# A change to a kernel

A Trainium2 kernel in raw Bass. Each change is traced through the code before it is run; then its result is given, and at the end why.

## The inputs

From the reference program:

~~~python
D_MODEL = 1024
BATCH = 1
SEQ = 256
DEPTH = 1
MIX_WIDTH = D_MODEL
PLE_DIM = 256
DA_WIDTH = MIX_WIDTH // 2
DA_HEADS = 4
DA_V_DIM = DA_WIDTH // DA_HEADS
DA_HEAD_DIM = DA_V_DIM // 2
ROT_DIM = DA_HEAD_DIM // 4
ROPE_THETA = 500000.0
Q_BLOCK = 128
HG_WIDTH = MIX_WIDTH - DA_WIDTH
HG_HEADS = 4
HG_KEY_DIM = HG_WIDTH // HG_HEADS
HG_VAL_DIM = HG_WIDTH // HG_HEADS
CHUNK = 64
D_FF = 2816
CONV_WIDTH = 3
EPS = 1e-6
IN_SPLIT_SIZES = (
    DA_HEADS * 2 * DA_HEAD_DIM,
    DA_HEADS * 2 * DA_HEAD_DIM,
    DA_HEADS * DA_V_DIM,
    HG_HEADS * HG_KEY_DIM,
    HG_HEADS * HG_KEY_DIM,
    HG_HEADS * HG_KEY_DIM,
    HG_HEADS * HG_VAL_DIM,
    HG_HEADS * HG_VAL_DIM,
)
IN_COLS = sum(IN_SPLIT_SIZES)
IN_SPLIT_POINTS = tuple(int(c) for c in np.cumsum(IN_SPLIT_SIZES)[:-1])
HEAD_DIM = 64
FOX_HEADS = 8
DSA_HEADS = 8
IDX_HEADS = 8
IDX_DIM = 32
TOPK_MAX = 256
ROPE_FRACTION = 4
N_SUBLAYERS = 3
NORM_EPS = 1e-6
FOX_WIDTH = FOX_HEADS * HEAD_DIM
def setup_inputs(seed=0):
    out = dict(first_inputs(seed))
    for name, value in second_inputs(seed + 1).items():
        if name != "x":
            out[name + "_2"] = value
    return out
def setup_inputs(seed=0):
    import zlib
    import numpy as np
    out = dict(_drawn_inputs(seed))
    spreads = {}
    factors = {'lam_q1': 8.0,
     'lam_k2': 2.871,
     'hg_lb_gamma': 3.599,
     'hg_norm_g': 2.838,
     'ffn_conv_b': 5.91,
     'norm_ple_g': 7.328,
     'ada_b_2': 3.561,
     'norm_g_2': 4.03,
     'fox_f_bias_2': 64.0,
     'fox_qk_g_2': 8.0,
     'dsa_qk_g_2': 8.0}
    for name, (base, spread) in spreads.items():
        noise = np.random.default_rng([zlib.crc32(name.encode()), seed]).standard_normal(out[name].shape)
        drawn = base * np.exp(spread * noise) if base else spread * noise
        out[name] = jnp.asarray(drawn.astype(out[name].dtype))
    for name, factor in factors.items():
        out[name] = (out[name] * factor).astype(out[name].dtype)
    return out
~~~

## The kernel

This version passes the check below. Parts that the changes do not touch are left out, as marked.

~~~python
from contextlib import ExitStack
import numpy as np
import concourse.bass as bass
from concourse import mybir
ALU = mybir.AluOpType
ACT = mybir.ActivationFunctionType
F32 = mybir.dt.float32
F32R = mybir.dt.float32r
I32 = mybir.dt.int32
BF16 = mybir.dt.bfloat16
AXX = mybir.AxisListType.X
P = 128
S = 256
TT = S // P
D = 1024
KT = D // P
# ... lines 17 to 29 left out
IN1, OUT1, FFN1, PLE, PGATE = 0, 16, 20, 53, 54
# ... lines 31 to 45 left out
NORM_AT = [j for j, (what, c) in enumerate(IN2_COLS) if what in ("fq", "fk", "dq") or (what, c) == ("misc", 0)]
# ... lines 47 to 63 left out
LEVELS = [128, 64, 32, 16, 8, 4, 2]
CONST = [("ident", 128), ("mean64", 128), ("causal", 256),
         ("admit", 256), ("levels", 128 * (len(LEVELS) - 1)), ("freq", 2), ("sel", 4), ("fold", 32)]
CONST_AT, CONST_N = offsets(CONST)
def constants():
# ... lines 69 to 81 left out
    for t in range(4):
        part("sel")[:, t] = p % 32 == 2 * t + 1 - p // 64
# ... lines 84 to 92 left out
def two_blocks(nc, A, out):
    with ExitStack() as ctx:
# ... lines 95 to 99 left out
        def sem(name):
            if name not in sems:
                sems[name] = ctx.enter_context(nc.semaphore(name))
            return sems[name]
# ... lines 104 to 127 left out
        nb = sb("nb", [KT, S])
# ... lines 129 to 144 left out
                if len(shape) == 4:
                    return v.rearrange("p (a b c d) -> p a b c d", b=shape[1], c=shape[2], d=shape[3])
                return v
            return take
# ... lines 149 to 155 stand in the diff
        accv = psA[:, :, :].rearrange("p a (b c) -> p (a b) c", b=2)
        def acc(o):
            return psA[:, o % 4, S * (o // 4):S * (o // 4) + S]
        def cst(name, n=None):
            at = CONST_AT[name]
            return con[:, at:at + (n or dict(CONST)[name])]
        ident = cst("ident")
        mean64 = cst("mean64")
# ... lines 164 to 167 left out
        eps, zero, one, nlam = (small[:, i:i + 1] for i in range(4))
# ... lines 169 to 221 left out
        fq2, dqT = take(KT, S), take(4, S)
# ... lines 223 to 226 left out
        Fc = take(S)
# ... lines 228 to 230 left out
        lgs = [m_w[0][:, 0:S], m_w[1][:, 0:S], m_p[0][:, 0:S]]
# ... lines 232 to 235 left out
        ikb = ksum
        nb_flat = nb[:, :, :].rearrange("p a b -> p (a b)")
        relu = [nb_flat[:, 512 * (i % 4):512 * (i % 4) + 512] for i in range(6)]
        fk2 = gbS
        mcT = nb[:, 4, :]
        Fone = nb[:, 5, :]
# ... lines 242 to 248 left out
        def _(sp):
# ... lines 250 to 377 left out
            for g in range(4):
                t, half = g // 2, slice(512 * (g % 2), 512 * (g % 2) + 512)
# ... lines 380 to 391 left out
        def _(act):
            a_ = nc.scalar
            def hi(b, i=0):
                if isinstance(i, int) and b + 3 * i >= CHUNKS:
                    return
                assert b != HI_POOL
                act.wait_ge(sem(f"raw{b % 3}"), raw_count(b, i))
                if b >= RING:
                    act.wait_ge(sem("wt_used"), b - 2 + 3 * i)
                a_.copy(whi[b % 3][:, :], raw[b % 3][:, :]).then_inc(sem("hi_ready"), 1)
# ... lines 402 to 407 left out
            def norm(m, need, shift, meanwhile=None, first=0):
                if m != 1 and m != 5:
                    a_.preload_act_table_set("natural_log_exp_and_others")
# ... lines 411 to 423 left out
                                  bias=shift(k)).then_inc(sem("hhi_ready"), 1)
# ... lines 425 to 433 left out
            norm(0, lambda k: k // 2 + 1, lambda k: zero, lambda: hi(0))
            hi(2)
# ... lines 436 to 438 left out
            a_.copy(pTh[:, :, :], psA[:, 3, :].rearrange("p (k s) -> p k s", k=2)).then_inc(sem("p_hi"), 1)
# ... lines 440 to 445 left out
            def place(n):
                act.wait_ge(sem("lev_mm"), n + 1)
                for t in range(TT):
                    src = psA[:, 2 * (n % 2) + t, :].rearrange("p (h s) -> p h s", h=4)
                    tq = 1 - t if n == 0 else t
                    ins = a_.copy(AT[:, t, :, P * tq:P * tq + P], src)
                ins.then_inc(sem("lev_placed"), 1)
            def log_keys(heads):
                act.wait_ge(sem("ksum_ready"), heads[-1] // 4 + 1)
# ... lines 455 to 461 stand in the diff
                two = bank.rearrange("p (a s) -> p a s", a=2)
                if j in LEVEL_AT:
                    level_exp(LEVEL_AT.index(j))
                if j != 12:
                    act.wait_ge(sem("wt_used"), IN1 + j + 1)
# ... lines 467 to 477 left out
                    a_.copy(kT[:, half:half + 2, :], two).then_inc(sem("in1_read_act"), 1)
                elif j == 13:
                    for t in range(2):
# ... lines 481 to 492 stand in the diff
                    a_.activation(gT, gT, ACT.Silu).then_inc(sem("g_ready"), 1)
                    a_.activation(condT, colB("c", 0, 8), ACT.Silu).then_inc(sem("cond_ready"), 1)
                    act.wait_ge(sem("reduced"), 1)
# ... lines 496 to 500 left out
                    a_.preload_act_table_set("natural_log_exp_and_others")
                    a_.activation(lamt[:, 2:4], lamt[:, 0:2], ACT.Exp).then_inc(sem("lam_exp"), 1)
                if j in LEVEL_AT[1:3]:
                    place(LEVEL_AT.index(j) - 1)
            hg_src = [psA[:, 2 + h, :].rearrange("p (a s) -> p a s", a=2) for h in range(2)]
# ... lines 506 to 522 left out
            def da_exp(n):
# ... lines 524 to 526 left out
                for m in range(2):
                    a_.activation(da_p[n % 3][:, m, :], psX[:, 2 + n % 2, 256 * m:256 * m + 256], ACT.Exp,
                                  bias=da_s[:, 2 * n + m:2 * n + m + 1], scale=1.0,
                                  accum_out=da_s[:, 32 + 2 * n + m:33 + 2 * n + m]).then_inc(sem("da_exp"), 1)
            def da_copy(n):
# ... lines 532 to 535 left out
                a_.copy(da_w[h % 2][:, :, P * qt:P * qt + P],
                        psA[:, n % 2, 0:256].rearrange("p (k q) -> p k q", k=2)).then_inc(sem("da_wt"), 1)
            da_exp(0)
            hi(IN1 + 16)
            da_exp(1)
            act.wait_ge(sem("wt_used"), IN1 + 16)
            for t in range(2):
                a_.copy(dvt[:, t, :], psX[:, t, :]).then_inc(sem("in1_read_act"), 1)
            hi(IN1 + 17)
# ... lines 545 to 548 left out
            norm_root("hg", lambda half: psX[:, half, :])
# ... lines 550 to 554 left out
            hi(OUT1 + 2)
# ... lines 556 to 562 left out
            norm_root("da", lambda half: psA[:, half, :])
            norm_hi("da", 0)
            for j in range(1, 4):
                hi(OUT1 + j + 2)
                squares(1, range(2 * j - 2, 2 * j), need_pairs(X_OUT1))
            def gate_rows():
                for half in range(2):
                    act.wait_ge(sem("gate_rows"), half + 1)
                    a_.copy(grow[:, 512 * half:512 * half + 512], psX[:, 2 + half, :]).then_inc(sem("gate_rows_set"), 1)
            def ffn(b, f, before_last=None):
# ... lines 573 to 582 left out
                def step(i):
                    hi(b + 5, i)
                    act.wait_ge(sem("actf_ready"), FSTEP * f + i + 1)
                    gate(i + 1)
                    if isinstance(i, int):
                        hidden_hi(i + 1, 2)
                        hi(b + 6, i)
                        hi(b + 7, i)
                        return
                    hi(b + 6, i)
                    hi(b + 7, i)
                    act.wait_ge(sem("wt_used"), b + 5 + 3 * i)
                    hidden_hi(i + 1)
                hi(b + 2)
# ... lines 597 to 599 left out
                hi(b + 3)
                hi(b + 4)
# ... lines 602 to 611 left out
            hi(PLE + 2)
            for j in range(4):
                hi(PGATE + j + 2)
# ... lines 615 to 628 left out
            ffn(FFN2, 1)
            norm(4, lambda k: X_FFN2 + k + 1, lambda k: modT[:, 24 + k:25 + k])
            def head_rms(n):
                w = 256 if IN2_COLS[NORM_AT[n]][0] == "misc" else 512
# ... lines 633 to 639 stand in the diff
            def evict(j):
                what, c0 = IN2_COLS[j]
                act.wait_ge(sem("wt_used"), IN2 + j + 1)
                bank = psX[:, (j % 3 if j < FOX else (j - FOX) % 2), :]
                two = bank.rearrange("p (a s) -> p a s", a=2)
                if j in NORM_AT:
                    w = 256 if what == "misc" else 512
                    if j:
                        act.wait_ge(sem("m_mean"), NORM_AT.index(j))
# ... lines 649 to 651 left out
                    if what == "dq":
                        half = 2 * (NORM_AT.index(j) - 5)
# ... lines 654 to 663 left out
            for j in range(FOX):
                hi(IN2 + j + 2)
                if j - 1 in NORM_AT:
                    head_rms(NORM_AT.index(j - 1))
                evict(j)
                if j == 3:
                    act.wait_ge(sem("mc_tr"), 1)
# ... lines 671 to 677 stand in the diff
                    a_.activation(lgs[1][0:8, :], lgs[1][0:8, :], ACT.Exp, scale=-1.0).then_inc(sem("ff_act"), 1)
                    act.wait_ge(sem("ff_act"), 2)
                    a_.activation(lgs[1][0:8, :], lgs[1][0:8, :], ACT.Ln, bias=one[0:8, :]).then_inc(sem("ff_act"), 1)
            def head_exp(tag, h):
# ... lines 682 to 695 left out
            def heads_out(tag, base, c):
                act.wait_ge(sem(f"{tag}_pv"), 4 * c + 4)
                dst = slice(4 * base + 2 * c, 4 * base + 2 * c + 2)
                a_.copy(oh[:, dst, :], psA[:, 2 + c, :].rearrange("p (a s) -> p a s", a=2)).then_inc(sem(f"{tag}_ohi"), 1)
# ... lines 700 to 705 left out
            for h in range(8):
                hi(IN2 + FOX + h + 2)
# ... lines 708 to 726 left out
            hi(IN2 + 18)
            head_exp("dsa", 1)
            for h in range(8):
# ... lines 730 to 732 left out
                if h == 1:
                    evict(16)
                    hi(BRANCH)
                if h == 4:
                    evict(17)
                    hi(BRANCH + 1)
# ... lines 739 to 742 left out
            hi(BRANCH + 2)
            act.wait_ge(sem("in2_read_act"), len(ACT_READS))
            for c in range(2):
                if c:
                    hi(BRANCH + 3)
                a_.activation(gaS[:, 4 * c:4 * c + 4, :], gaS[:, 4 * c:4 * c + 4, :], ACT.Sigmoid)
                a_.activation(gbS[:, 4 * c:4 * c + 4, :], gbS[:, 4 * c:4 * c + 4, :], ACT.Sigmoid).then_inc(sem("gb_ready"), 1)
            a_.preload_act_table_set("natural_log_exp_and_others")
            for c in range(2):
                if c:
                    hi(BRANCH + 4)
                    hi(BRANCH + 5)
# ... lines 755 to 765 left out
            for t in range(TT):
                a_.copy(xrow[:, t, :], psA[:, 2 * t:2 * t + 2, :].rearrange("p a b -> p (a b)")).then_inc(sem("x_rows_set"), 1)
            ffn(FFN3, 2, gate_rows)
        @block.vector
        def _(dve):
            v_ = nc.vector
            chain = [0, 0, 0]
            def link(ins):
                chain[0] += 1
                ins.then_inc(sem("dve_link"), 1)
                dve.wait_ge(sem("dve_link"), chain[0] + chain[1] * chain[2])
            def lo(b, i=0):
                if isinstance(i, int) and b + 3 * i >= CHUNKS:
                    return
                if b == HI_POOL:
                    dve.wait_ge(sem("hi_pool"), 1)
                else:
                    dve.wait_ge(sem("hi_ready"), b + 3 * i + (1 if b < HI_POOL else 0))
                v_.tensor_tensor(wlo[b % 3][:, :], raw[b % 3][:, :], whi[b % 3][:, :].bitcast(F32),
                                 ALU.subtract).then_inc(sem("lo_ready"), 1)
# ... lines 786 to 791 left out
            def norm(m, gain, shift, between=None):
                dve.wait_ge(sem("root_ready"), m + 1)
                def low(k):
                    dve.wait_ge(sem("hhi_ready"), KT * m + k + 1)
                    v_.scalar_tensor_tensor(hl[:, k, :], nb[:, k, :], shift(k), hh[:, k, :].bitcast(F32),
                                            ALU.add, ALU.subtract).then_inc(sem("hlo_ready"), 1)
# ... lines 798 to 831 left out
            v_.tensor_tensor(ge[:, :, 0, :], gm[:, :, 0, :], mx, ALU.subtract)
            v_.tensor_tensor(ge[:, :, 1, :], gm[:, :, 1, :], mx, ALU.subtract).then_inc(sem("gam_ready"), 1)
# ... lines 834 to 836 left out
            link(v_.tensor_tensor(mx, ge[:, :, 0, :], ge[:, :, 1, :], ALU.add))
# ... lines 838 to 840 left out
            v_.tensor_scalar(omlb, lb, -1.0, 1.0, ALU.mult, ALU.add).then_inc(sem("lb_ready"), 1)
            dve.wait_ge(sem("p_hi"), 1)
            v_.tensor_tensor(pTl[:, :, :], psA[:, 3, :].rearrange("p (k s) -> p k s", k=2), pTh[:, :, :].bitcast(F32),
                             ALU.subtract).then_inc(sem("p_lo"), 1)
            def angles(part):
# ... lines 846 to 849 left out
                if part == 0:
                    dve.wait_ge(sem("pos_loaded"), 128)
                    dve.wait_ge(sem("con_loaded"), 16)
                    freq = cst("freq")
# ... lines 854 to 857 left out
                elif part == 1:
                    link(v_.tensor_scalar(kr, ang, float(1 / (2 * np.pi)), magic, ALU.mult, ALU.add))
                    link(v_.tensor_scalar(kr, kr, -magic, None, ALU.add))
                elif part == 2:
                    link(v_.scalar_tensor_tensor(red, kr, -c1, ang, ALU.mult, ALU.add))
                    link(v_.scalar_tensor_tensor(red, kr, -c2, red, ALU.mult, ALU.add))
                else:
                    link(v_.scalar_tensor_tensor(red, kr, -c3, red, ALU.mult, ALU.add))
# ... lines 866 to 874 left out
            def diffs(n):
                if n >= 2:
                    dve.wait_ge(sem("lev_mm"), n - 1)
                if n == 0:
                    Q, K = qk_of(n)
                    tot_b = Eb[:, :, 0, 128:129].broadcast_to([P, 4, P])
                    tot_f = Ef[:, :, 0, 128:129].broadcast_to([P, 4, P])
                    v_.tensor_copy(Q[:, :, 1, :], Ef[:, :, 1, 1:129])
                    v_.tensor_tensor(Q[:, :, 0, :], tot_b, Eb[:, :, 0, 0:128], ALU.subtract)
                    v_.tensor_tensor(K[:, :, 0, :], tot_f, kf[:, :, 0, :], ALU.subtract)
# ... lines 885 to 893 left out
                mf = f0[:, :, :, H:H + 1].broadcast_to([P, 8, nb_, H])
                mb = b0[:, :, :, H:H + 1].broadcast_to([P, 8, nb_, H])
                v_.tensor_tensor(q[:, :, :, H:B], f1[:, :, :, H:B], mf, ALU.subtract)
                fk, bk = (x.rearrange("p r (b s) -> p r b s", s=B) for x in (kfr, kbr))
                v_.tensor_tensor(k[:, :, :, 0:H], mf, fk[:, :, :, 0:H], ALU.subtract)
                v_.tensor_tensor(q[:, :, :, 0:H], mb, b0[:, :, :, 0:H], ALU.subtract)
                v_.tensor_tensor(k[:, :, :, H:B], bk[:, :, :, H:B], mb, ALU.subtract).then_inc(sem("lev_diff"), 1)
            def scaled(n):
                dve.wait_ge(sem("lev_exp"), n + 1)
                qf = qk[n % 2][:, 0, :]
                v_.tensor_tensor(qf, qf, hqT.rearrange("p h s -> p (h s)"), ALU.mult).then_inc(sem("lev_qk"), 1)
            def place(n):
                dve.wait_ge(sem("lev_mm"), n + 1)
                dve.wait_ge(sem("lev_placed"), n)
                for t in range(TT):
                    src = psA[:, 2 * (n % 2) + t, :].rearrange("p (h s) -> p h s", h=4)
                    m = cst("levels")[:, (n - 2) * P:(n - 1) * P] if n <= 7 else ident
                    m = m.bitcast(I32).unsqueeze(1).broadcast_to([P, 4, P])
                    ins = v_.copy_predicated(AT[:, t, :, P * t:P * t + P], m, src)
# ... lines 913 to 921 stand in the diff
                c = trig[:, table, 0, :]
                s = trig[:, table, 1, :]
                if width == 2:
                    c, s = (v.unsqueeze(1).broadcast_to([P, 2, S]) for v in (c, s))
# ... lines 926 to 928 left out
                return v_.tensor_tensor(x, x, tmp, ALU.add)
            def rotate(n):
                x = (qT, kT)[n % 2][:, 2 * (n // 2):2 * (n // 2) + 2, :]
                dve.wait_ge(sem("in1_read_act"), (9, 11, 10, 12)[n])
                if n:
# ... lines 934 to 940 stand in the diff
                if j == 2:
                    angles(3)
                    for i in range(2):
                        v_.tensor_tensor_reduce(lamp[:, i, :], lamr[:, 2 * i, :], lamr[:, 2 * i + 1, :], 1.0, 0.0,
                                                ALU.mult, ALU.add, lamt[:, i:i + 1]).then_inc(sem("lam_ready"), 1)
# ... lines 946 to 951 left out
                if j == 3:
                    dve.wait_ge(sem("in1_read_act"), 4)
                    dve.wait_ge(sem("ksum_ready"), 1)
                    for h in range(4):
                        ins = v_.scalar_tensor_tensor(ksum[:, h, :], kin[:, 4 + h, :], omlb[:, 4 + h:5 + h], ksum[:, h, :],
                                                      ALU.mult, ALU.add)
                    ins.then_inc(sem("ksum_ready"), 1)
                if j == 4:
                    for d in range(8):
                        dve.wait_ge(sem("lf_ready"), d + 1)
                        for t in range(TT):
                            ins = v_.tensor_tensor_scan(E[:, d, t, 1:129], ones[:, :], lf[:, d, P * t:P * t + P], 0.0,
                                                        ALU.mult, ALU.add)
# ... lines 965 to 970 stand in the diff
                if j == 9:
                    dve.wait_ge(sem("act_set"), 3)
                    dve.wait_ge(sem("lam_exp"), 1)
                    v_.scalar_tensor_tensor(nlam, lamt[:, 3:4], -LAMBDA_INIT, lamt[:, 2:3], ALU.add,
# ... lines 975 to 982 stand in the diff
                v_.tensor_reduce(da_s[:, 2 * n:2 * n + 2], sc, AXX, ALU.max, negate=True).then_inc(sem("da_max"), 1)
            def da_diag(n):
                dve.wait_ge(sem("da_exp"), 2 * n + 2)
# ... lines 986 to 991 left out
            hg_src = [psA[:, 2 + h, :].rearrange("p (a s) -> p a s", a=2) for h in range(2)]
            def norm_scale(tag, half, gain, silu):
                hs = slice(2 * half, 2 * half + 2)
# ... lines 995 to 1000 left out
                ins.then_inc(sem(f"{tag}_of"), 1)
            def norm_lo(tag, half, step):
                dve.wait_ge(sem(f"{tag}_ohi"), half + 1)
# ... lines 1004 to 1014 stand in the diff
            da_max(2)
            lo(IN1 + 17)
            da_diag(2)
# ... lines 1018 to 1026 left out
            lo(OUT1 + 2)
# ... lines 1028 to 1035 left out
            for j in range(4):
                if j:
                    lo(OUT1 + j + 2)
                if j < 3:
                    dve.wait_ge(sem("wt_used"), OUT1 + j + 1)
                    x = xT[:, 2 * j:2 * j + 2, :]
                    v_.tensor_tensor(x, x, psW[:, j % 3, :].rearrange("p (a s) -> p a s", a=2), ALU.add).then_inc(sem("x_ready"), 1)
            dve.wait_ge(sem("out1_half"), 1)
            v_.tensor_tensor(xT[:, 6, :], xT[:, 6, :], psW[:, 0, 0:S], ALU.add).then_inc(sem("x_ready"), 1)
            dve.wait_ge(sem("wt_used"), OUT1 + 4)
            v_.tensor_tensor(xT[:, 7, :], xT[:, 7, :], psW[:, 1, 0:S], ALU.add).then_inc(sem("x_ready"), 1)
            gatep = psW[:, 0, :].rearrange("p (a s) -> p a s", a=2)
            upp = psW[:, 1, :].rearrange("p (a s) -> p a s", a=2)
            def conv(f, nb_, i, first):
# ... lines 1050 to 1052 left out
                for t in range(2):
# ... lines 1054 to 1058 left out
                    link(v_.tensor_scalar(ft, gatep[:, t, :], tap(1), tap(3), ALU.mult, ALU.add))
                    link(v_.scalar_tensor_tensor(ft[:, 1:S], gatep[:, t, 0:S - 1], tap(0), ft[:, 1:S], ALU.mult, ALU.add))
                    ins = v_.scalar_tensor_tensor(ft[:, 0:S - 1], gatep[:, t, 1:S], tap(2), ft[:, 0:S - 1], ALU.mult, ALU.add)
                ins.then_inc(sem("conv_ready"), 1)
            def ada_piece(u, r=0, ks=KT, group=None):
# ... lines 1064 to 1069 left out
                for k in range(ks):
# ... lines 1071 to 1073 left out
                    else:
                        ins = v_.scalar_tensor_tensor(acc, w[:, k, :], c, acc, ALU.mult, ALU.add)
# ... lines 1076 to 1078 left out
                if r or ks == KT:
# ... lines 1080 to 1084 left out
                    v_.tensor_reduce(dst, ada_t[:, 0:n].rearrange("p (b k) -> p b k", k=32), AXX, ALU.add).then_inc(sem("ada_part"), 1)
# ... lines 1086 to 1091 left out
            def hidden_lo(f, i, first, q=0):
                dve.wait_ge(sem("fhi_ready"), FSTEP * f + 1 + i + first)
                dve.wait_ge(sem("actf_ready"), FSTEP * f + 1 + i + first)
                v_.tensor_tensor(ol[:, q:q + 2, :], f_a, oh[:, q:q + 2, :].bitcast(F32), ALU.subtract).then_inc(sem("flo_ready"), 1)
# ... lines 1096 to 1121 left out
            def rows_out():
                dve.wait_ge(sem("gate_rows_set"), 2)
                dve.wait_ge(sem("x_rows_set"), 2)
                for g in range(4):
# ... lines 1126 to 1129 left out
                    v_.tensor_tensor(y, y, part_sum[:, g, :], ALU.add).then_inc(sem("out_ready"), 1)
            def ffn(b, f, gate):
# ... lines 1132 to 1163 left out
                for k in range(KT):
# ... lines 1165 to 1168 left out
                    if gate is None:
                        ins = v_.tensor_tensor(xT[:, k, :], xT[:, k, :], acc(k), ALU.add)
                    else:
                        ins = v_.scalar_tensor_tensor(xT[:, k, :], acc(k), gate(k), xT[:, k, :], ALU.mult, ALU.add)
                    ins.then_inc(sem("x_ready"), 1)
                lo(b + 34)
# ... lines 1175 to 1177 left out
            lo(PLE + 2)
# ... lines 1179 to 1182 left out
            link(v_.tensor_scalar(gain_s, gain_s, eps, 1.0 / D, ALU.add, ALU.mult))
            for k in range(KT):
                v_.tensor_scalar(gsq[:, k, :], ones[:, :], gain_s[:, k:k + 1], None, ALU.mult).then_inc(sem("gsq_ready"), 1)
            for j in range(4):
                lo(PGATE + j + 2)
                dve.wait_ge(sem("pg_sig"), j + 1)
                dve.wait_ge(sem("wt_used"), PLE + 1)
                if j == 3:
                    for t in range(2):
# ... lines 1192 to 1194 left out
                        v_.tensor_tensor(xT[:, 6 + t, :], xT[:, 6 + t, :], sg, ALU.add).then_inc(sem("x_ready"), 1)
                    break
                v = slice(2 * j, 2 * j + 2)
                sg = f_s[:, j % 2, :].rearrange("p (a s) -> p a s", a=2)
                link(v_.tensor_tensor(sg, sg, accv[:, v, :], ALU.mult))
                v_.tensor_tensor(xT[:, v, :], xT[:, v, :], sg, ALU.add).then_inc(sem("x_ready"), 1)
# ... lines 1201 to 1207 left out
            def normed(n):
                what = IN2_COLS[NORM_AT[n]][0]
                w = 256 if what == "misc" else 512
                dve.wait_ge(sem("m_root"), n + 1)
                gain = {"fq": foxg_q, "fk": colB("foxg", 1), "dq": dsag_q, "misc": colB("dsag", 1)}[what]
                if what in ("fq", "fk"):
                    x = (fq2 if what == "fq" else fk2)[:, 4 * (n // 3):4 * (n // 3) + 4, :].rearrange("p (a b) s -> p a b s", b=2)
                    src, rt = (v.rearrange("p (a s) -> p a s", a=2) for v in (psW[:, NORM_AT[n] % 3, :], m_rt))
                    for half in range(2):
                        r = slice(64 * half, 64 * half + 64)
                        ins = v_.scalar_tensor_tensor(x[r, :, half, :], src[r], gain[r], rt[r], ALU.mult, ALU.mult)
                    ins.then_inc(sem("in2_read_dve"), 1)
                    return
                if what == "dq":
                    dst = dqT[:, 2 * n - 10:2 * n - 8, :].rearrange("p a s -> p (a s)")
                    src = dst
                else:
                    dst = dkT
                    src = psW[:, NORM_AT[n] % 3, 0:w]
                v_.scalar_tensor_tensor(dst, src, gain, m_rt[:, 0:w], ALU.mult, ALU.mult).then_inc(sem("in2_read_dve"), 1)
            def rotate_pairs(n):
                x, table = ((ikT, 2), (dkT, 1), (iqT, 2), (dqT[:, 0:2, :], 1), (dqT[:, 2:4, :], 1))[n]
                if n:
                    dve.wait_ge(sem("rot2_done"), n)
                if n == 0:
                    dve.wait_ge(sem("misc_act"), 1)
                if n == 1:
                    dve.wait_ge(sem("in2_read_dve"), 3)
                if n == 2:
                    dve.wait_ge(sem("in2_read_act"), ACT_READS.index(FOX - 1) + 1)
                if n > 2:
                    dve.wait_ge(sem("in2_read_dve"), n + 3)
                two = n >= 2
                rotary(x, table, 2 if two else 1,
                       m_xn.rearrange("p (a s) -> p a s", a=2) if two else m_xn[:, 0:S]).then_inc(sem("rot2_done"), 1)
            def spread_keys():
                dve.wait_ge(sem("rot2_done"), 1)
                for t in range(4):
# ... lines 1246 to 1285 stand in the diff
                    dve.wait_ge(sem(f"{tag}_pt"), h - 2)
                elif tag == "dsa":
                    dve.wait_ge(sem("fox_pt"), h + 6)
                bank, m = SC_BANK[h % 2], m_p[(h + M_P[tag]) % 3]
                for qt in range(2):
# ... lines 1291 to 1293 left out
                    link(v_.tensor_tensor_reduce(v, s, b, 1.0, -3e38, ALU.add, ALU.max, m_s[:, c:c + 1]))
# ... lines 1295 to 1305 left out
            def out_lo(tag, base, c):
                dve.wait_ge(sem(f"{tag}_ohi"), c + 1)
                dst = slice(4 * base + 2 * c, 4 * base + 2 * c + 2)
                v_.tensor_tensor(ol[:, dst, :], psA[:, 2 + c, :].rearrange("p (a s) -> p a s", a=2),
                                 oh[:, dst, :].bitcast(F32), ALU.subtract).then_inc(sem(f"{tag}_olo"), 1)
            causal = cst("causal")
            def index_sum(qt, i):
# ... lines 1313 to 1315 left out
                for m in range(n):
# ... lines 1317 to 1319 left out
                    else:
                        link(v_.scalar_tensor_tensor(sc, r, g, sc, ALU.mult, ALU.add))
            def admitted(qt):
                d = (sc0, sc1[:, P:2 * P])[qt]
                v_.tensor_tensor(d, d, cst("admit")[:, P:2 * P], ALU.add).then_inc(sem("ix_sum"), 1)
# ... lines 1325 to 1329 left out
                    link(v_.match_replace(sc, top8, sc, PICKED))
            def picked(qt):
                sc = (sc0, sc1)[qt]
                link(v_.tensor_scalar(sc, sc, 0.5 * PICKED, BIG, ALU.is_gt, ALU.mult))
# ... lines 1334 to 1345 stand in the diff
                    index_sum(0, 0)
                if h == 2:
                    admitted(0)
# ... lines 1349 to 1351 left out
                if h == 4:
                    rotate_pairs(3)
                if h == 5:
                    pick(1, 2)
                if h == 6:
                    rotate_pairs(4)
# ... lines 1358 to 1364 left out
                if h in (2, 3):
                    dve.wait_ge(sem("in2_read_act"), ACT_READS.index(FOX + h - 1) + 1)
                    normed(3 + h)
# ... lines 1368 to 1384 left out
            lo(IN2 + 18)
            head_max("dsa", 1, sc0, sc1)
            out_lo("fox", 0, 1)
            for h in range(8):
# ... lines 1389 to 1392 left out
                if h == 2:
                    lo(BRANCH)
                if h == 5:
                    lo(BRANCH + 1)
                    out_lo("dsa", 1, 0)
            out_lo("dsa", 1, 1)
            for c in range(2):
                lo(BRANCH + 2 * c + 2)
                lo(BRANCH + 2 * c + 3)
                dve.wait_ge(sem("wt_used"), BRANCH + 2 * c + 2)
                for t in range(2):
# ... lines 1404 to 1406 left out
                    ya, yb = ((psX if c else psA)[:, i + t, :].rearrange("p (a s) -> p a s", a=2) for i in (0, 2))
# ... lines 1408 to 1413 left out
                    v_.tensor_tensor(mg, ga, gb, ALU.add).then_inc(sem("mg_ready"), 1)
                    dve.wait_ge(sem("mg_hi"), 2 * c + t + 1)
                    dve.wait_ge(sem("mg_ready"), 2 * c + t + 1)
                    v_.tensor_tensor(hl[:, k:k + 2, :], mg, hh[:, k:k + 2, :].bitcast(F32),
                                     ALU.subtract).then_inc(sem("mg_lo"), 1)
            for j in range(4):
                lo(OUT2 + j + 2)
# ... lines 1421 to 1424 left out
                for t in range(2):
# ... lines 1426 to 1429 left out
                    v_.scalar_tensor_tensor(xT[:, k, :], y, modT[:, 40 + k:41 + k],
                                            xT[:, k, :], ALU.mult, ALU.add).then_inc(sem("x_ready"), 1)
# ... lines 1432 to 1434 left out
        def _(pe):
# ... lines 1436 to 1454 left out
            def gemm_pair(b, banks, m, warm=0, between=None):
# ... lines 1456 to 1462 left out
                            pe.wait_ge(sem("hhi_ready"), KT * m + k + 1)
# ... lines 1464 to 1469 left out
                for n in range(2):
                    wh = kview(whi[(b + n) % 3], KT)
                    for k in range(KT):
                        if n == 0:
                            pe.wait_ge(sem("hlo_ready"), KT * m + k + 1)
# ... lines 1475 to 1540 left out
            nlev = len(LEVELS) + 2
# ... lines 1542 to 1619 left out
            gemm_tok512(IN1 + 14, psX[:, 1, :], 0, 1).then_inc(sem("wt_used"), 1)
# ... lines 1621 to 1625 left out
            gemm_tok512(IN1 + 15, psX[:, 1, :], 1, 1).then_inc(sem("wt_used"), 1)
            scores(1, 1)
            pe.wait_ge(sem("lev_placed"), nlev)
# ... lines 1629 to 1692 left out
            def ffn(b, f, m, acc_free):
# ... lines 1694 to 1716 left out
                if f == 2:
                    pe.wait_ge(sem("gate_diag"), KT)
                    for half in range(2):
                        pe.matmul(psX[:, 2 + half, :], ones[:, :], gdiag[:, half, :], start=True, stop=True).then_inc(sem("gate_rows"), 1)
# ... lines 1721 to 1776 left out
            def read_done(j):
                if j in ACT_READS:
                    pe.wait_ge(sem("in2_read_act"), ACT_READS.index(j) + 1)
                else:
                    pe.wait_ge(sem("in2_read_dve"), NORM_AT.index(j) + 1)
            gemm_pair(IN2, [psW[:, 0, :], psW[:, 1, :]], 4, 0)
            head_mean(0)
            for j in range(2, FOX):
                what, c0 = IN2_COLS[j]
                if j >= 3:
                    read_done(j - 3)
# ... lines 1788 to 1793 left out
                if j - 1 in NORM_AT:
                    head_mean(NORM_AT.index(j - 1))
# ... lines 1796 to 1801 left out
            def head_scores(tag, score, h):
                if h >= 2:
                    pe.wait_ge(sem(f"{tag}_max"), 2 * (h - 2) + 2)
                score(h, SC_BANK[h % 2]).then_inc(sem(f"{tag}_sc"), 1)
# ... lines 1806 to 1815 left out
            def head_pv(tag, v_of, h):
                pe.wait_ge(sem(f"{tag}_wt"), h + 1)
                w = m_w[h % 2]
                rows = slice(64 * (h % 2), 64 * (h % 2) + 64)
                t = h // 2
                dst = psA[rows, 2 + t // 2, 256 * (t % 2):256 * (t % 2) + 256]
# ... lines 1822 to 1824 left out
            def fox_score(h, bank):
                for qt in range(2):
                    w = P * (qt + 1)
                    ins = pe.matmul(bank[:, P * qt:P * qt + w], fq2[:, h, P * qt:P * qt + P], fk2[:, h, 0:w], start=(qt == 0),
# ... lines 1829 to 1832 left out
            def dsa_score(h, bank):
                r = slice(64 * (h % 2), 64 * (h % 2) + 64)
# ... lines 1835 to 1841 left out
            def beside(g, t):
                b = IN2 + FOX + g
                if t == 0:
                    read_done(FOX + g - 2)
                ins = (tok_half if g == 0 else gemm_half)(b, psX[:, g % 2, 256 * t:256 * t + 256], t)
                if t:
                    ins.then_inc(sem("wt_used"), 1)
            def dots(i):
# ... lines 1850 to 1857 left out
                if i < 2:
                    q, k = iqT[:, i, 0:P], ikb[:, :, 0:P]
                else:
                    q, k = iqT[:, (i - 2) // 2, P:2 * P], ikb[:, 2 * (i % 2):2 * (i % 2) + 2, :]
                pe.matmul(psS[:, 0:512].rearrange("p (a k) -> p a k", k=P if i < 2 else S), q, k, start=True,
# ... lines 1863 to 1872 stand in the diff
                    dots(1)
                if h in (2, 3):
                    pe.wait_ge(sem("ix_relu"), h + 1)
# ... lines 1876 to 1905 left out
            def branch(j, outs):
# ... lines 1907 to 1909 left out
                for o in outs:
                    for k in range(4):
                        ins = mm3((psX if c else psA)[:, 2 * br + o // 2, 256 * (o % 2):256 * (o % 2) + 256], (b, 4),
# ... lines 1913 to 1922 left out
            read_done(FOX + 10)
            for j in (2, 3):
                branch(j, range(4))
            def merged(j, pairs):
                if pairs[0] == 0:
                    have(OUT2 + j)
                for q in pairs:
                    pe.wait_ge(sem("mg_lo"), q + 1)
                    for k in (2 * q, 2 * q + 1):
                        for t in range(2):
                            ins = mm3(psA[:, j, 256 * t:256 * t + 256], (OUT2 + j, KT), lambda w: w[:, k, P * t:P * t + P],
# ... lines 1934 to 1939 left out
            gemm(OUT2 + 2, psA[:, 2, :], hh, hl)
            gemm_halves(OUT2 + 3, psX[:, 0:2, 0:S], hh, hl, "out2_half", lambda t: None, lambda: means(5, range(4)))
            means(5, range(4, KT))
            pe.wait_ge(sem("x_ready"), X_OUT2 + KT)
            for t in range(TT):
                for k in range(KT):
                    ins = pe.transpose(psA[:, 2 * t + k // 4, P * (k % 4):P * (k % 4) + P],
# ... lines 1947 to 1969 left out
~~~

## The check

Each version is built for the chip and then run in the instruction-level simulator with its race detector on. The run must end, and the outputs must be finite and agree with the reference within bounds. A version can fail by a data race, a semaphore race, a deadlock, NaN or inf, wrong values, a read of memory that it has not written, or a refusal by the build. The simulator fills memory that was never written with NaN and refuses most reads of bytes that still belong to an earlier tile. The race detector takes semaphore waits and drains, with what follows from them, as order. Queue order serves between TensorE's matmuls and transposes, except in the row-tile case below; on another engine it does not order a compute instruction's write after an earlier compute instruction's read, whatever the distance. It also counts as data races, when nothing orders them, two engines on one PSUM bank and 32-partition quadrant, reads included; two matmuls from different row tiles of one tiling mode into one bank and quadrant; and two Pool instructions in which different Q7 cores both read or both write the same 16 partitions, the cores being counted from each operand's start partition. A wait on an engine's compute instruction covers its earlier compute instructions. Most reads of SBUF or PSUM bytes last written under another tensor's name are refused, padding included.

## Change 1, to the kernel above

~~~diff
--- before.py
+++ after.py
@@ -149,7 +149,7 @@
         psA = ps("psA", [4, 512])
         psX = ps("psX", [4, 512])
         psW = psX[:, 0:3, :]
-        SC_BANK = [psX[:, 2, :], psA[:, 1, :]]
+        SC_BANK = [psA[:, 1, :], psX[:, 2, :]]
         PT_BANK = {"fox": [psA[:, 0, :]], "dsa": [psA[:, 0, :], psX[:, 3, :]]}
         M_P = {"fox": 0, "dsa": 2}
         psS = psX[:, 3, :]
@@ -455,7 +455,7 @@
                 for d in heads:
                     a_.activation(kin[:, d, :], kin[:, d, :], ACT.Ln, bias=tiny, scale=omlb[:, d:d + 1]).then_inc(sem("lnk_ready"), 1)
             for j, (what, c0) in enumerate(IN1_COLS[:BESIDE1]):
-                if j not in (0, 4):
+                if j not in (0, 4, 5):
                     hi(IN1 + j + 2)
                 bank = psW[:, j % 3, :]
                 half = (j % 2) * 2
@@ -481,12 +481,12 @@
                         a_.copy(hvt[:, t, :], psW[:, t, :]).then_inc(sem("in1_read_act"), 1)
                 if j == 3:
                     hi(IN1 + 6)
-                    a_.preload_act_table_set("natural_log")
+                    a_.preload_act_table_set("natural_log_exp_and_others")
                     log_f(range(4))
                     log_f(range(4, 8))
+                    hi(IN1 + 7)
                     log_keys(range(4))
                     log_keys(range(4, 8))
-                    a_.preload_act_table_set("exp_and_others")
                 if j == 7:
                     a_.preload_act_table_set("silu_and_others")
                     act.wait_ge(sem("in1_read_act"), 8)
@@ -633,7 +633,6 @@
                 act.wait_ge(sem("m_mean"), n + 1)
                 if n:
                     act.wait_ge(sem("in2_read_dve"), n)
-                a_.preload_act_table_set("natural_log_exp_and_others")
                 a_.activation(m_rt[:, 0:w], psS[:, 0:w], ACT.Ln, bias=eps).then_inc(sem("m_ln"), 1)
                 act.wait_ge(sem("m_ln"), n + 1)
                 a_.activation(m_rt[:, 0:w], m_rt[:, 0:w], ACT.Exp, scale=-0.5).then_inc(sem("m_root"), 1)
@@ -671,7 +670,6 @@
                     tok = psS[:, 0:S].rearrange("p (t c) -> p t c", t=2)
                     a_.copy(iwt, tok[:, :, 32:40]).then_inc(sem("misc_act"), 1)
                     a_.copy(dvt2, tok[:, :, 64:128]).then_inc(sem("misc_act"), 1)
-                if j == 4:
                     act.wait_ge(sem("ff_x"), 1)
                     a_.activation(lgs[1][0:8, :], lgs[0][0:8, :], ACT.Abs).then_inc(sem("ff_act"), 1)
                     act.wait_ge(sem("ff_act"), 1)
@@ -913,9 +911,14 @@
                 ins.then_inc(sem("lev_placed"), 1)
             nlev = len(LEVELS) + 2
             def level(n):
+                if n == 0:
+                    scaled(0)
                 if n + 1 < nlev - 1:
                     diffs(n + 1)
-                scaled(n)
+                if n:
+                    scaled(n)
+                if n == nlev - 2:
+                    rotate(0)
                 if n >= 3:
                     place(n - 1)
             def rotary(x, table, width, tmp):
@@ -934,7 +937,8 @@
                     dve.wait_ge(sem("rot1_done"), n)
                 rotary(x, 0, 2, rot1.rearrange("p (a s) -> p a s", a=2)).then_inc(sem("rot1_done"), 1)
             for j, (what, c0) in enumerate(IN1_COLS[:BESIDE1]):
-                lo(IN1 + j + 2)
+                if j != 5:
+                    lo(IN1 + j + 2)
                 half = (j % 2) * 2
                 if j < 3:
                     angles(j)
@@ -965,6 +969,7 @@
                     link(ins)
                     dve.wait_ge(sem("lnk_ready"), 4)
                     v_.tensor_tensor(kf, Ef[:, :, :, 1:129], kf, ALU.subtract)
+                    lo(IN1 + 7)
                     dve.wait_ge(sem("lnk_ready"), 8)
                     link(v_.tensor_tensor(kb, Eb[:, :, :, 0:128], kb, ALU.add))
                     diffs(0)
@@ -975,8 +980,6 @@
                                             ALU.subtract).then_inc(sem("setup_done"), 1)
                 if j in LEVEL_AT:
                     level(LEVEL_AT.index(j))
-                if j >= 11:
-                    rotate(j - 11)
             def da_max(n):
                 dve.wait_ge(sem("da_sc"), n + 1)
                 sc = psX[:, 2 + n % 2, :].rearrange("p (m k) -> p m k", m=2)
@@ -1004,11 +1007,13 @@
                 at = step + 2 * half
                 v_.tensor_tensor(ol[:, at:at + 2, :], hn_of[:, 2 * half:2 * half + 2, :], oh[:, at:at + 2, :].bitcast(F32),
                                  ALU.subtract).then_inc(sem(f"{tag}_olo"), 1)
+            rotate(1)
             place(7)
-            rotate(3)
+            rotate(2)
             da_max(0)
             place(8)
             da_diag(0)
+            rotate(3)
             da_max(1)
             lo(IN1 + 16)
             da_diag(1)
@@ -1246,40 +1251,49 @@
                     rows = slice(32 * t, 32 * t + 32)
                     ins = v_.tensor_copy(ikb[rows, t, :], ikT[rows, :])
                 ins.then_inc(sem("ikb_ready"), 1)
+            def decay_rows():
+                dve.wait_ge(sem("ff_x"), 1)
+                link(v_.tensor_scalar(lgs[2][0:8, :], lgs[0][0:8, :], 0.0, None, ALU.min))
+                dve.wait_ge(sem("ff_act"), 3)
+                link(v_.tensor_tensor(lgs[2][0:8, :], lgs[2][0:8, :], lgs[1][0:8, :], ALU.subtract))
+                link(v_.tensor_tensor_scan(Fc[0:8, :], one[0:8, :].broadcast_to([8, S]), lgs[2][0:8, :], 0.0, ALU.mult, ALU.add))
+                v_.tensor_copy(Fc[64:72, :], Fc[0:8, :])
+                v_.tensor_copy(Fone[32:40, :], Fc[0:8, :])
+                link(v_.tensor_copy(Fone[96:104, :], Fc[0:8, :]))
+            def decay_heads():
+                for t in range(4):
+                    for r, h in ((slice(64, 128), 2 * t), (slice(0, 64), 2 * t + 1)):
+                        v_.tensor_scalar(fk2[r, h, :], Fone[r], cst("sel")[r, t:t + 1], None, ALU.mult)
+                for r, half in ((slice(64, 128), 0), (slice(0, 64), 1)):
+                    ins = v_.tensor_copy(fq2[r, half:8:2, :], Fc[r].unsqueeze(1).broadcast_to([64, 4, S]))
+                ins.then_inc(sem("F_ready"), 1)
             for j in range(FOX):
+                if j == 6:
+                    normed(4)
                 lo(IN2 + j + 2)
-                if j >= 6:
-                    rotate_pairs(j - 6)
-                if j == 7:
-                    spread_keys()
-                if j - 1 in NORM_AT:
-                    normed(NORM_AT.index(j - 1))
-                if j == 2:
+                if j == 0:
                     v_.memset(Fc, 0.0)
+                    dve.wait_ge(sem("hlo_ready"), 5 * KT)
                     link(v_.memset(Fone, 0.0))
                     for half in range(2):
                         v_.memset(Fc[64 * half + 32:64 * half + 40, :], -1.0)
                         ins = v_.memset(Fone[64 * half:64 * half + 8, :], 1.0)
                     link(ins)
+                if j == 2:
+                    link(v_.memset(ikb, 0.0))
+                if j == 4:
+                    decay_rows()
+                if j - 1 in NORM_AT and j != 6:
+                    normed(NORM_AT.index(j - 1))
                 if j == 3:
                     dve.wait_ge(sem("in2_read_act"), 1)
                     v_.tensor_scalar(lgs[0][0:8, :], mcT[0:8, :], ffb, None, ALU.add).then_inc(sem("ff_x"), 1)
+                if j == 4:
+                    decay_heads()
                 if j == 5:
-                    dve.wait_ge(sem("ff_x"), 1)
-                    link(v_.tensor_scalar(lgs[2][0:8, :], lgs[0][0:8, :], 0.0, None, ALU.min))
-                    dve.wait_ge(sem("ff_act"), 3)
-                    link(v_.tensor_tensor(lgs[2][0:8, :], lgs[2][0:8, :], lgs[1][0:8, :], ALU.subtract))
-                    link(v_.tensor_tensor_scan(Fc[0:8, :], one[0:8, :].broadcast_to([8, S]), lgs[2][0:8, :], 0.0, ALU.mult, ALU.add))
-                    v_.tensor_copy(Fc[64:72, :], Fc[0:8, :])
-                    v_.tensor_copy(Fone[32:40, :], Fc[0:8, :])
-                    link(v_.tensor_copy(Fone[96:104, :], Fc[0:8, :]))
-                    for t in range(4):
-                        for r, h in ((slice(64, 128), 2 * t), (slice(0, 64), 2 * t + 1)):
-                            v_.tensor_scalar(fk2[r, h, :], Fone[r], cst("sel")[r, t:t + 1], None, ALU.mult)
-                    for r, half in ((slice(64, 128), 0), (slice(0, 64), 1)):
-                        ins = v_.tensor_copy(fq2[r, half:8:2, :], Fc[r].unsqueeze(1).broadcast_to([64, 4, S]))
-                    ins.then_inc(sem("F_ready"), 1)
-                    link(v_.memset(ikb, 0.0))
+                    rotate_pairs(0)
+                    rotate_pairs(1)
+                    spread_keys()
             def head_max(tag, h, bias0, bias1):
                 dve.wait_ge(sem(f"{tag}_sc"), h + 1)
                 if h >= 3:
@@ -1334,12 +1348,11 @@
             assert TOPK // 8 == 8
             head_max("fox", 0, causal[:, P:2 * P], causal)
             head_diag("fox", 0)
+            rotate_pairs(2)
             for h in range(8):
                 lo(IN2 + FOX + h + 2)
                 if h < 7:
                     head_max("fox", h + 1, causal[:, P:2 * P], causal)
-                if h == 0:
-                    rotate_pairs(2)
                 if h == 1:
                     dve.wait_ge(sem("misc_act"), 3)
                     link(v_.tensor_scalar(iwt, iwt, 8 ** -0.5, None, ALU.mult))
@@ -1863,10 +1876,12 @@
                           stop=True).then_inc(sem("ix_dots"), 1)
             pe.wait_ge(sem("setup_done"), 1)
             pe.wait_ge(sem("F_ready"), 1)
-            read_done(5)
+            pe.wait_ge(sem("in2_read_dve"), 4)
             head_scores("fox", fox_score, 0)
             for h in range(8):
                 beside(h, 0)
+                if h == 0:
+                    read_done(5)
                 if h < 7:
                     head_scores("fox", fox_score, h + 1)
                 if h == 1:
~~~

### Trace

1. The diff in order:
- `SC_BANK` swaps: even heads use `psA[:,1]`, odd heads `psX[:,2]`.
- ACT, first projection: `hi(IN1+7)` moves from trip 5 to trip 3; one combined log/exp table replaces two.
- ACT, second projection: a preload inside `head_rms` goes; the `ff_act` chain moves from j=4 to j=3.
- DVE `level`: level 0 scales before `diffs(1)`; `rotate(0)` sits in level 7.
- DVE: `lo(IN1+7)` moves into j=4; `rotate(1)`, `(2)`, `(3)` are spread among `place` and `da_max`.
- DVE, second projection: `Fc`/`Fone` memsets at j=0, `ikb` memset at j=2, decay at j=4, pair rotations and `spread_keys` at j=5, `normed(4)` before `lo` at j=6, `rotate_pairs(2)` before the fox loop.
- PE: head 0 waits `in2_read_dve` 4; `read_done(5)` moves before head 1.

2. Does `hi(IN1+7)` on trip 3 lock ACT? It waits `wt_used >= IN1+5`, so it needs the gemm of chunk IN1+4. Its high part was issued at ACT trip 2 and `lo(IN1+4)` at DVE trip 2. Its bank is `4 % 3 = 1`, last read for j=1. Raw slot `(IN1+7)%3` was last held by IN1+4, whose low part is done. None of these needs `log_keys`. Chunk order stays 5, 6, 7, with trips 4 and 5 skipped on ACT. DVE skips only trip 5, so each chunk is counted once.

3. `lo(IN1+7)` writes the `wlo` slot of IN1+4. It waits for `hi_ready` of IN1+7, which ACT raised only after `wt_used` showed that gemm finished. That orders the overwrite. DVE reaches it after `lnk_ready` 4, and ACT issues the high part before `log_keys(range(4))`, so there is no cycle.

4. Are the activation tables right? The Trainium skill on ScalarE's activation LUTs says `natural_log_exp_and_others` holds exp and ln, so log work and later exponentials share it. In the second projection `norm(4)` preloads the same set because m is neither 1 nor 5. Exp, Ln and the filler Abs need no other anchor. The same page puts abs in every set.

5. Level 0: `scaled(0)` waits `lev_exp` 1. Its difference came from `diffs(0)` at j=4, and `level_exp(0)` is issued by ACT on that level's own trip. It does not need `diffs(1)`. `nlev = 7+2 = 9`, so `n == nlev-2` is level 7 and `rotate(0)` is called once, provided `LEVEL_AT` has eight entries; that line is left out, but `place(7)` and `place(8)` after the loop fit that count.

6. The rotations still run 0, 1, 2, 3, and each waits `rot1_done` n before it reuses `rot1`. The `in1_read_act` limits are 9, 11, 10, 12; ACT reaches them without a rotation in the printed lines. Can `da_max(0)` wait for a score that needs `rotate(3)`? Tiles 0:2 of `qT` and `kT` are finished by rotations 0 and 1, and both precede it. Rotations 2 and 3 serve tiles 2:4. PE's exact `rot1_done` waits are left out, so this stays a limited uncertainty.

7. Second projection: `normed(n)` uses `4*(n//3)`, and the explicit j=6 call is n=4. With `read_done(5)` retained, position 5 is the second fk group. Normal indices 0 and 1 feed fox heads 0 to 3; 3 and 4 feed heads 4 to 7. DVE releases 0 to 3 by j=5, and 4 at j=6.

8. Is `Fone` overwritten while norm 4 still reads `nb`? The new wait is `hlo_ready >= 5*KT = 40`. Norm 4 ends at `8*4+8 = 40`, and each low part itself waited for its `hhi_ready`. Both readers of `nb[:,5]` are finished. `Fc` is cleared before that wait, but the norm's root already depends on the completed FFN results. What its `take` slot overlays is left out. The zero memsets precede a `link`, then the -1.0 and 1.0 rows are written and linked, so all read rows exist.

9. Does ACT block at j=3? DVE at j=3 needs `hi(IN2+5)` and `in2_read_act` 1. ACT has issued `evict(2)` on the trip before and issues `hi(IN2+5)` first on this one, both before waiting on `ff_x`. DVE therefore posts `ff_x` 1. ACT makes Abs, Exp and Ln, and `ff_act` reaches 3 for DVE at j=4. DVE reads `lgs[1]` only after that third increment.

10. `decay_rows` links its minimum, subtract and scan. The last copy's link covers the earlier two copies. `decay_heads` writes rows 64:128 of even heads and 0:64 of odd heads; `normed` writes the opposite halves, so the later norms do not destroy decay. `F_ready` follows all the copies.

11. At j=5 `rotate_pairs(0)` waits `misc_act` 1 and pair 1 waits `in2_read_dve` 3, already raised by norm 2. `spread_keys` comes after the linked zero of `ikb`. The shared temporary is `m_xn`. ACT's squares for j=5 would race with it if they used that name, but that destination is in left-out lines; nothing printed shows such a use.

12. At j=6 `normed(4)` waits root 5 before DVE gives `lo(IN2+8)`. PE reaches the mean after gemm 6, whose low part was issued at DVE j=4. ACT's preceding `hi(IN2+8)` needs gemm 5 only. The chain closes. `rotate_pairs(2)` waits for `evict(7)`, needing chunk IN2+7, whose low part DVE issued at j=5.

13. PSUM: head 0 writes `psA[:,1]`, whose FFN accumulator reads precede norm 4. It needs no release of `psX[:,2]`. Count 4 covers its q and k, and `F_ready` covers decay rows. Before head 1 uses `psX[:,2]`, `read_done(5)` waits count 5, matching `5 % 3 = 2`. That also precedes head 4, the first user of norm 4's keys. Head 2 returns to `psA[:,1]` after `fox_max >= 2`, and head 3 to `psX[:,2]` after 4. The skill's PSUM page demands separation per bank and quadrant; these waits give it. The fox-to-dsa handover keeps parity, though its waits are left out.

14. No printed line yields a certain fault. The riskiest new access is head 1 in `psX[:,2]`, closed by `read_done(5)`; next is the `Fone` clear, closed by `hlo_ready` 40. The residual risks are hidden `rot1_done` thresholds (deadlock) and hidden aliases of `m_xn`, `Fc` and `ikb` (race). The forecast is a pass.

Verdict before the run: it passes the check (chance of passing: 66 in 100).

### Result

The version passed the check.

## Why change 1 passed

A near version failed with a data race:

~~~text
RaceCondition: Single-core race (core 0)
WRITE(nb) without proper synchronization with prior op READ(nb) which is DVE instruction #739, but this WRITE is only synchronized with DVE instructions through #733.
[cut]
~~~

From that version to this one:

~~~diff
--- before.py
+++ after.py
@@ -1274,4 +1274,5 @@
                 if j == 0:
                     v_.memset(Fc, 0.0)
+                    dve.wait_ge(sem("hlo_ready"), 5 * KT)
                     link(v_.memset(Fone, 0.0))
                     for half in range(2):
~~~

The easiest place to break was the clear of `Fone`. It moves from trip j=2 to j=0, just after `norm(4)`. `Fone` is `nb[:, 5, :]`, and the norm's `low(k)` reads `nb[:, k, :]` on the same Vector queue. The check's stated rule decides: off TensorE, queue order does not order a write after an earlier read.

On the old trip, `normed(0)` at j=1 had already waited `m_root`. That root follows PE's `gemm_pair(IN2, ..., 4, 0)`, which waits `hlo_ready` up to `KT * m + k + 1` = 40, so every low part was complete. At j=0 no such chain is printed, and `dve.wait_ge(sem("hlo_ready"), 5 * KT)` takes its place. Five norms of 8 increments make 40, and the last comes from `norm(4)`. ACT's high parts are covered too, since each `low(k)` waits its `hhi_ready`.

The near version differs only by that wait. Its message names a WRITE of `nb` against a READ that is DVE instruction #739, with order known only through #733. The write is likely the zero memset of `Fone` and the read likely `low(5)`; the message does not print the slice. What the chip would do is not run.

The trace in hindsight. The forecast was right. Step 8 decided it: it named both readers of `nb[:, 5, :]` and recounted the wait as 8*4+8 = 40. Step 14 ranked the `Fone` clear second, although the near run shows it to be a real break point.



The pass settles, for the checker only, the doubts left open on the overlay of `Fc` (step 8), the shared `m_xn` (step 11) and the hidden `rot1_done` waits (step 6). Steps 5, 6, 8, 11 and 13 rested partly on left-out lines.

To carry over. When a memset of a buffer that aliases a norm's input moves earlier on the Vector queue, find the semaphore wait that covers the last read by that same engine, and count its value, because the check does not take queue order for a write after a read.
